# A change to a kernel

A Trainium2 kernel in raw Bass. Each change is traced through the code before it is run; then its result is given, and at the end why.

## The inputs

From the reference program:

~~~python
D_MODEL = 1024
BATCH = 1
SEQ = 1024
DEPTH = 1
CHUNK = 64
QBLOCK = 128
EPS = 1e-6
GLA_HEADS = 4
GLA_DK = 64
GLA_DV = 128
GLA_GATE_RANK = 16
GLA_GATE_NORMALIZER = 16.0
GLA_LOG_GATE_MIN = -1.0
MLA_HEADS = 8
MLA_Q_RANK = 256
MLA_KV_RANK = 128
MLA_NOPE = 64
MLA_ROPE = 32
MLA_V = 64
ROPE_BASE = 10000.0
GLA_QK_W = GLA_HEADS * GLA_DK
GLA_V_W = GLA_HEADS * GLA_DV
D_PROJ = 2 * GLA_QK_W + 2 * GLA_V_W + GLA_GATE_RANK + MLA_Q_RANK + MLA_KV_RANK + MLA_ROPE
D_MIX = GLA_V_W + MLA_HEADS * MLA_V
D_FF = 4 * D_MODEL
kernel_name = 'hymba_gla_mla_sqrelu_chunk_causal'
_drawn_inputs = setup_inputs
def setup_inputs(seed: int = 0) -> dict:
    key = jax.random.key(seed)
    ks = jax.random.split(key, 20)
    f32 = jnp.float32
    def w(k, shape, fan_in):
        return jax.random.normal(k, shape, f32) * fan_in ** -0.5
    def gain(k, shape):
        return 1.0 + 0.05 * jax.random.normal(k, shape, f32)
    x = jax.random.normal(ks[0], (BATCH, SEQ, D_MODEL), f32)
    offset = jax.random.randint(ks[1], (BATCH, 1), 0, 64, dtype=jnp.int32) * CHUNK
    positions = (offset + jnp.arange(SEQ, dtype=jnp.int32)[None, :]).astype(jnp.int32)
    return {
        'x': x,
        'positions': positions,
        'attn_norm': gain(ks[2], (DEPTH, D_MODEL)),
        'w_in': w(ks[3], (DEPTH, D_MODEL, D_PROJ), D_MODEL),
        'w_gate_up': w(ks[4], (DEPTH, GLA_GATE_RANK, GLA_QK_W), GLA_GATE_RANK),
        'b_gate': 0.1 * jax.random.normal(ks[5], (DEPTH, GLA_QK_W), f32),
        'gla_out_norm': gain(ks[6], (DEPTH, GLA_DV)),
        'q_a_norm': gain(ks[7], (DEPTH, MLA_Q_RANK)),
        'w_uq': w(ks[8], (DEPTH, MLA_Q_RANK, MLA_HEADS * (MLA_NOPE + MLA_ROPE)), MLA_Q_RANK),
        'kv_a_norm': gain(ks[9], (DEPTH, MLA_KV_RANK)),
        'w_ukv': w(ks[10], (DEPTH, MLA_KV_RANK, MLA_HEADS * (MLA_NOPE + MLA_V)), MLA_KV_RANK),
        'q_head_norm': gain(ks[11], (DEPTH, MLA_NOPE + MLA_ROPE)),
        'k_head_norm': gain(ks[12], (DEPTH, MLA_NOPE + MLA_ROPE)),
        'w_out': w(ks[13], (DEPTH, D_MIX, D_MODEL), D_MIX),
        'mlp_norm': gain(ks[14], (DEPTH, D_MODEL)),
        'w_up': w(ks[15], (DEPTH, D_MODEL, D_FF), D_MODEL),
        'w_down': w(ks[16], (DEPTH, D_FF, D_MODEL), D_FF),
    }
def setup_inputs(seed=0):
    import zlib
    import numpy as np
    out = dict(_drawn_inputs(seed))
    spreads = {}
    factors = {'b_gate': 15.71,
     'q_a_norm': 8.0,
     'kv_a_norm': 7.91,
     'q_head_norm': 8.0,
     'k_head_norm': 8.0,
     'w_gate_up': 7.217,
     'gla_out_norm': 8.0,
     'mlp_norm': 4.596}
    for name, (base, spread) in spreads.items():
        noise = np.random.default_rng([zlib.crc32(name.encode()), seed]).standard_normal(out[name].shape)
        drawn = base * np.exp(spread * noise) if base else spread * noise
        out[name] = jnp.asarray(drawn.astype(out[name].dtype))
    for name, factor in factors.items():
        out[name] = (out[name] * factor).astype(out[name].dtype)
    return out
~~~

## The kernel

This version passes the check below. Parts that the changes do not touch are left out, as marked.

~~~python
from contextlib import ExitStack
import concourse.bass as bass
from concourse import mybir
F32 = mybir.dt.float32
F32R = mybir.dt.float32r
I32 = mybir.dt.int32
ALU = mybir.AluOpType
ACT = mybir.ActivationFunctionType
AX = mybir.AxisListType
P = 128
T, D, FF = 1024, 1024, 4096
NB = T // P
KT = D // P
W = 512
NH = D // W
EPS = 1e-6
CHUNK = 64
GH, GDK, GDV, GR = 4, 64, 128, 16
GT = GH * GDK // P
GATE_NORM, LOG_GATE_MIN = 16.0, -1.0
MH, QR, KVR, NOPE, ROPE, MV = 8, 256, 128, 64, 32, 64
DQK = NOPE + ROPE
# ... lines 23 to 29 left out
RING = 4
SLICES = 10
FT = W // P
IN_GROUPS, OUT_GROUPS = 4, NH
UG = FF // W
UP_RING = 3
UW = W // 2
KP = KT // 2
# ... lines 38 to 47 left out
D_STEPS = PAIRS * len(PASSES)
# ... lines 49 to 51 left out
TWO_PI = 6.283185307179586
TWO_PI_A = 6.28125
# ... lines 54 to 59 stand in the diff
    x_d = x[0].rearrange("(b p) d -> b p d", p=P)
    out_d = out[0].rearrange("(b p) d -> b p d", p=P)
# ... lines 62 to 66 left out
    with ctx:
        ctx.enter_context(nc.allow_non_contiguous_dma(reason="gains and positions of a few KB, laid by partition"))
        def sem(name):
            return ctx.enter_context(nc.semaphore(name))
        base = -(-nc.sbuf_base // 64) * 64
        KB = 1024
        def at(name, shape, offset, dt=F32):
            return nc.alloc_sbuf_tensor_at(name, shape, dt, offset=base + offset)
        A, B, X, E, RAW, GB, C = 0, 64 * KB, 128 * KB, 160 * KB, 192 * KB, 200 * KB, 204 * KB
        a_hi = at("a_hi", [P, 2, KT, W], A, F32R)
        a_lo = at("a_lo", [P, 2, KT, W], A + 32 * KB, F32R)
        raw = at("raw", [P, RING, W], RAW)
        x0 = at("x0", [P, NB, D], X)
        gain = at("gain", [P, D], GB)
        wi_hi = at("wi_hi", [P, SLICES, W], B, F32R)
# ... lines 82 to 89 stand in the diff
        freq = at("freq", [P, HALF], 118 * KB)
        m_qk = at("m_qk", [P, 2, 2 * MH, DQK], 128 * KB)
        m_sq = at("m_sq", [P, 2 * MH, DQK], 140 * KB)
        m_rc = at("m_rc", [P, 2 * MH, 2, HALF], 158 * KB)
# ... lines 94 to 100 stand in the diff
        z_stage = at("z_stage", [P, 2, W], 170 * KB)
        zm = at("zm", [P, NB, ZM], 174 * KB)
        tanh_g = at("tanh_g", [P, W], 188 * KB)
        junk = at("junk", [P, QR], 118 * KB + 512)
        gqk = at("gqk", [P, 2, DQK], GB)
        gn = at("gn", [P, GDV], GB + 768)
        wgate = at("wgate", [GR, GH * GDK], GB + 1280)
# ... lines 108 to 130 left out
        up_raw = [at(f"up_raw{n}", [P, KT, UW], offset) for n, offset in enumerate((120 * KB, RAW, 64 * KB, 72 * KB))]
# ... lines 132 to 167 left out
        bg = small("bg", [P, GT])
        ga = small("ga", [P, 3])
# ... lines 170 to 182 left out
        ps = ctx.enter_context(nc.psum_tensor("ps", [P, 8, W], F32))
        def bank4(n, parts=P):
            return ps[0:parts, n, :].rearrange("p (h c) -> p h c", c=P)
        def a_block(tile, k, b):
            return tile[:, b // 4, k, b % 4 * P:(b % 4 + 1) * P]
        x_in = [sem(f"x_in{b}") for b in range(NB)]
        raw_in = [sem(f"raw_in{s}") for s in range(RING)]
# ... lines 190 to 196 stand in the diff
        gqk_ready = sem("gqk_ready")
        rope_arg, rope_ready = sem("rope_arg"), sem("rope_ready")
        slice_free = sem("slice_free")
        qkT_ready, qkT_out, gateT_ready, gateT_out = sem("qkT_ready"), sem("qkT_out"), sem("gateT_ready"), sem("gateT_out")
        logit_ready, logit_out, softplus_ready = sem("logit_ready"), sem("logit_out"), sem("softplus_ready")
# ... lines 202 to 206 left out
        ogT_ready, g_mix_hi, g_mix_lo, cum_ready = sem("ogT_ready"), sem("g_mix_hi"), sem("g_mix_lo"), sem("cum_ready")
        qf_ready = sem("qf_ready")
        c_ss_ready, c_rs_ready, c_ready = sem("c_ss_ready"), sem("c_rs_ready"), sem("c_ready")
        cT_ready, cT_out, qkv_ready, qkv_out = sem("cT_ready"), sem("cT_out"), sem("qkv_ready"), sem("qkv_out")
# ... lines 211 to 216 left out
        pn_ready = sem("pn_ready")
        pT_ready, pT_out, pT_out2, pv_done = sem("pT_ready"), sem("pT_out"), sem("pT_out2"), sem("pv_done")
# ... lines 219 to 232 stand in the diff
        block = ctx.enter_context(nc.Block())
        IDENT, FREQ, ONES = 1, 2, 3
        def raw_value(q, k):
# ... lines 236 to 241 stand in the diff
        UP_ORDER = ([(g, product) for g in range(2) for product in (P1, P2)]
                    + [(g, product) for g in range(UG) for product in range(7) if g >= 2 or product >= P5])
# ... lines 244 to 253 left out
            return (6 if g == 1 and product in (P1, P2) else BANK_OF[product]) + i
        ALL_T = 4 * NB // 2
# ... lines 256 to 262 stand in the diff
                    P7: two[:, 0:KP, :], P3: one[:, KP:KT, :], P4: two[:, KP:KT, :]}[product]
        def up_factor(product):
# ... lines 265 to 267 left out
            half, ks = {P1: (0, slice(0, KP)), P2: (0, slice(KP, KT)), P5: (1, slice(0, KP)), P3: (1, slice(KP, KT))}[product]
            return a_hi[:, half, ks, :], a_lo[:, half, ks, :]
        def t_place(n, b):
            cols = slice((b - NB // 2) * P, (b - NB // 2 + 1) * P)
# ... lines 272 to 279 left out
        def raw_right(t):
            return {P5: 2, P1: 1, P7: 2, P6: 1, P2: 1, P3: 2, P4: 0}[pass_of(t)]
        LEFT_STEPS = [t for t in range(D_STEPS) if raw_left(t)]
        RIGHT_STEPS = [t for t in range(D_STEPS) if raw_right(t)]
        def left_landed(t):
            n = LEFT_STEPS.index(t)
# ... lines 286 to 292 stand in the diff
        def right_raw(t, n):
            return r_raw[:, RIGHT_STEPS.index(t) % 4, n, :]
        def right_source(t):
            f = t % PAIRS
            return t_all[f // 4][:, f % 4, :] if pass_of(t) in (P5, P6, P4) else right_raw(t, 0)
# ... lines 298 to 305 left out
        def row_tile(q, k):
            return OUT_ORDER[k] if IN_GROUPS <= q < Q_UP else k
        START = [6, 8, 11, 13, 16, 18, 20, 22]
        LATENT_SUMS, LATENTS, LATENTS_T, HEADS, HEAD_SUMS, HEAD_NORMS = -1, 0, 1, 2, 3, 4
        HEADS_T_AT = [at_step + (6 if b < NB // 2 else 5) for b, at_step in enumerate(START)]
        def prep(s, stage):
# ... lines 312 to 318 stand in the diff
        BEHIND = 3
# ... lines 320 to 341 left out
        @block.sync
# ... lines 343 to 349 stand in the diff
                    piece(0, k, w_in_d[k, :, C_MLA:C_MLA + MLA_W])
                    sp.dma_start(raw[:, k % RING, MLA_W:ZM],
                                 w_in_d[k, :, C_GATE:C_GATE + GR]).then_inc(raw_in[k % RING], 16)
# ... lines 353 to 358 left out
            def queries(u):
                if u >= 2:
                    sp.wait_ge(s_ready, UNIT * (u - 1))
                p, half = divmod(u, 2)
# ... lines 363 to 375 left out
            def stores(s):
# ... lines 377 to 386 left out
                if b is not None:
                    blk = slice(b * P, (b + 1) * P)
                    sp.wait_ge(qT_out, b + 1)
                    sp.dma_start(q_d[:, :, blk].rearrange("h d t -> d h t"), q_stage[:, :, :]).then_inc(q_stored, 16)
                    sp.wait_ge(kT_out, b + 1)
                    sp.dma_start(k_d[:, :, blk].rearrange("h d t -> d h t"), k_stage[:, :, :]).then_inc(k_stored, 16)
                if s == HEADS_T_AT[-1]:
# ... lines 394 to 398 left out
                    for n in range(2):
                        half = slice(n * NB // 2, (n + 1) * NB // 2)
                        sp.dma_start(m_v[:, half, :], v_d[half].rearrange("b p n -> p b n")).then_inc(v_in[n], 16)
                    queries(1)
            for q in range(IN_GROUPS):
# ... lines 404 to 406 left out
                if q == 0:
                    sp.wait_ge(alo_done, 2 * NB)
                    sp.dma_start(m_uq[:, :, :], w_uq[0].rearrange("(k p) n -> p k n", p=P)).then_inc(mla_w_in, 16)
                    sp.dma_start(m_ukv[:, :], w_ukv[0]).then_inc(mla_w_in, 16)
# ... lines 411 to 438 left out
            def up_load(g, half):
                tile, landed, _ = up_buffer(g, half)
                sp.dma_start(tile[:, :, :], w_up_d[2 * g + half]).then_inc(landed, 16)
            sp.wait_ge(z_ready, NB * (IN_GROUPS + 1))
# ... lines 443 to 469 left out
            def w_tile(f, k, n):
                return w_down_d[2 * f + k, :, n * W:(n + 1) * W]
            def down_load(t):
                product, f = pass_of(t), t % PAIRS
                if product == P5:
                    if f >= 4:
                        sp.wait_ge(dlhi_done, t - 3)
                    if f in (4, 8, 12):
                        sp.wait_ge(part_ready, 2 * (turn_of(UG - 1, (P6, P7, P4)[f // 4 - 1]) + 1))
                    if f % 2 == 0 and f >= 10:
                        all_stored(f // 2 + 1)
                    sp.dma_start(s_all[f // 4][:, f % 4, :], h_d[HS1, f]).then_inc(s1_in[f % 4], 16)
                if raw_left(t):
# ... lines 483 to 487 left out
                    if product == P1 and f == 0:
                        for k in range(2):
                            sp.wait_ge(keep_stored[k], 16 * UG // 2)
                    sp.dma_start(l_raw[:, n % 4, :], h_d[kind, f]).then_inc(l_in[n % 4], 16)
                if raw_right(t):
                    n = RIGHT_STEPS.index(t)
                    if n >= 4:
                        sp.wait_ge(drlo_done, RIGHT_STEPS[n - 4] + 1)
# ... lines 496 to 502 stand in the diff
                    hidden_stores(max(g, 1), (0, 1))
                if g + 2 < UG:
# ... lines 505 to 510 left out
            sp.wait_ge(ulo_done, turn_of(UG - 2, P4) + 1)
# ... lines 512 to 514 left out
            sp.wait_ge(ulo_done, turn_of(UG - 1, P3) + 1)
# ... lines 516 to 530 left out
            def result_out(half, n, last_pass):
                for k in range(4):
                    b, cols = 4 * half + k, slice(n * W, (n + 1) * W)
                    sp.wait_ge(y_out, 4 * PASS[last_pass] + k + 1)
                    sp.dma_start(out_d[b, :, cols], xs[:, XPOS[b], cols]).then_inc(stored, 16)
# ... lines 536 to 545 left out
        def _(pool):
            steps = [0]
            def step(ins):
                steps[0] += 1
                ins.then_inc(pool_step, 1)
                pool.wait_ge(pool_step, steps[0])
# ... lines 552 to 554 left out
            def low_part(q, k):
                pool.wait_ge(whi_done, KT * q + k + 1)
                pool.tensor_tensor(w_lo[q % 2][:, row_tile(q, k), :], raw[:, k % RING, :], w_hi[q % 2][:, row_tile(q, k), :].bitcast(F32),
                                   ALU.subtract).then_inc(wlo_done, 1)
            def in_low_part(q, k):
                width = ZM if q == 0 else W
                n = KT * q + k
                pool.wait_ge(whi_done, n + 1)
                pool.tensor_tensor(wi_lo[:, n % SLICES, 0:width], raw[:, k % RING, 0:width],
                                   wi_hi[:, n % SLICES, 0:width].bitcast(F32), ALU.subtract).then_inc(wlo_done, 1)
# ... lines 565 to 575 left out
            pool.dma_start(bg[:, :], b_gate[0].rearrange("(t p) -> p t", p=P)).then_inc(consts_in, 16)
            x_rstd(2)
            pool.dma_start(ga[:, 0:2], q_a_norm[0].rearrange("(t p) -> p t", p=P)).then_inc(consts_in, 16)
            pool.dma_start(ga[:, 2:3], kv_a_norm[0].rearrange("(t p) -> p t", p=P)).then_inc(consts_in, 16)
# ... lines 580 to 587 left out
            pool.memset(ones[:, :], 1.0).then_inc(const_ready, 1)
# ... lines 589 to 593 left out
            def behind(s):
                if s == NB - 1:
                    pool.wait_ge(phase_in, 64)
                    pool.tensor_scalar(gqk[:, 0, :], gqk[:, 0, :], SCALE, None, ALU.mult).then_inc(gqk_ready, 1)
# ... lines 598 to 602 left out
                if b is not None:
# ... lines 604 to 608 left out
                    pool.tensor_copy(m_qk[:, b % 2, MH:2 * MH, NOPE:DQK],
                                     zm[:, b, QR + KVR:MLA_W].unsqueeze(1).broadcast_to([P, MH, ROPE])).then_inc(kpe_ready, 1)
                b = prep(s, HEAD_SUMS)
                if b is not None:
                    pool.wait_ge(h_ss_ready, b + 1)
                    rsqrt(h_rs[:, :], h_ss[:, :], 1.0, h_rs_ready)
            pool.wait_ge(wlo_done, KT)
            for q in range(IN_GROUPS):
# ... lines 617 to 623 stand in the diff
            pool.memset(state[:, :, :, :], 0.0).then_inc(sc_zero, 1)
            def decays(c):
                pool.wait_ge(qkT_out, c + 1)
                pool.wait_ge(g_exp, 4 * c + 3)
                pool.tensor_tensor(g_ke[:, c % 2, :, :], g_ke[:, c % 2, :, :], g_k[:, c % 2, :, :],
                                   ALU.mult).then_inc(ke_ready, 1)
                pool.wait_ge(g_exp, 4 * c + 4)
                pool.tensor_tensor(g_qf[:, c % 2, :, :], g_qf[:, c % 2, :, :], g_q[:, c % 2, :, :],
                                   ALU.mult).then_inc(qf_ready, 1)
# ... lines 633 to 635 left out
            def normalize(i):
# ... lines 637 to 639 left out
                pool.tensor_scalar(rows, rows, m_rden[:, i % NB:i % NB + 1], 1.0, ALU.mult, ALU.mult).then_inc(pn_ready, 1)
# ... lines 641 to 656 left out
            def t_low(pos, which):
                b = XORD[pos]
                for n in which:
# ... lines 660 to 662 left out
                    pool.tensor_tensor(lo, t_new[n][:, :, :], hi.bitcast(F32), ALU.subtract).then_inc(tlo_done, 1)
            def up_low(g, product):
                n = turn_of(g, product)
                pool.wait_ge(uhi_done, n + 1)
                pool.tensor_tensor(ua_lo[n % UP_RING][:, :, :], up_source(g, product), ua_hi[n % UP_RING][:, :, :].bitcast(F32),
                                   ALU.subtract).then_inc(ulo_done, 1)
# ... lines 669 to 683 left out
            for t in range(D_STEPS):
                pool.wait_ge(dlhi_done, t + 1)
                pool.tensor_tensor(slot(dl_lo, t), left_source(t), slot(dl_hi, t).bitcast(F32),
                                   ALU.subtract).then_inc(dllo_done, 1)
        @block.scalar
        def _(act):
            steps = [0]
            def step(ins):
                steps[0] += 1
                ins.then_inc(act_step, 1)
                act.wait_ge(act_step, steps[0])
            def copy(dst, src, scale=1.0):
                return act.activation(dst, src, ACT.Copy, scale=scale)
            def in_high_part(q, k):
                width = ZM if q == 0 else W
                n = KT * q + k
                act.wait_ge(raw_in[k % RING], raw_value(q, k))
# ... lines 701 to 706 left out
                copy(wi_hi[:, n % SLICES, 0:width], raw[:, k % RING, 0:width]).then_inc(whi_done, 1)
            def high_part(q, k):
                act.wait_ge(raw_in[k % RING], raw_value(q, k))
                copy(w_hi[q % 2][:, row_tile(q, k), :], raw[:, k % RING, :]).then_inc(whi_done, 1)
# ... lines 711 to 718 left out
            def norm_hi(r, b):
                for j in range(2):
                    n = 2 * (NB * r + b) + j
                    act.wait_ge(xT_ready, n + 1)
                    copy(a_block(a_hi, slice(4 * j, 4 * j + 4), b), bank4(4 + j)).then_inc(ahi_done, 1)
# ... lines 724 to 728 left out
            def behind(s):
                b = heads_T(s)
                if b is not None:
# ... lines 732 to 735 left out
                    copy(q_stage[:, 4:8, :], bank4(5, DQK)).then_inc(qT_out, 1)
# ... lines 737 to 744 left out
                b = prep(s, LATENTS_T)
                if b is not None:
                    if b == 0:
                        act.wait_ge(alo_done, 2 * NB)
# ... lines 749 to 756 stand in the diff
                        copy(zgateT[:, i * W:(i + 1) * W], ps[0:GR, 5 + i, :]).then_inc(gateT_out, 1)
                b = prep(s, HEADS)
                if b is not None:
# ... lines 760 to 775 left out
                    act.activation(m_sq[:, :, :], qk, ACT.Square, scale=float(DQK) ** -0.5).then_inc(sq_ready, 1)
                if s == NB:
                    act.wait_ge(rope_arg, 1)
                    act.activation(sin[:, :, :], sin[:, :, :], ACT.Sin).then_inc(rope_ready, 1)
# ... lines 780 to 786 stand in the diff
            x_load(1)
            x_square(0)
# ... lines 789 to 796 left out
            for b in range(NB):
# ... lines 798 to 804 left out
                    for k in range(2):
                        in_high_part(1, k)
# ... lines 807 to 812 stand in the diff
                    if q == 2:
                        act.wait_ge(z_ready, NB * q + b + 1)
                        if b >= 1:
                            act.wait_ge(z_out, NB * q + b)
                        act.activation(tanh_g[:, :], ps[:, (NB * q + b) % 3, :], ACT.Tanh, scale=0.5).then_inc(tanh_ready, 1)
                    if q + 1 < IN_GROUPS and b in (0, NB - 1):
# ... lines 819 to 821 left out
            def gla_exps(c):
# ... lines 823 to 826 left out
                copy(g_k[:, c % 2, :, :], bank4(7)[:, GT:2 * GT, :]).then_inc(qkT_out, 1)
# ... lines 828 to 836 left out
            def gla_mix_hi(c):
                act.wait_ge(ogT_ready, c + 1)
                copy(a_block(a_hi, slice(0, GH), c), bank4(7)).then_inc(g_mix_hi, 1)
            def gla(c, n):
                if n == 2 and c >= 1:
                    gla_mix_hi(c - 1)
                if n == 4 and c + 1 < NB:
                    act.wait_ge(keT_ready, c + 1)
                    act.wait_ge(sc_ready, 2 * c + 2)
                    copy(ke_tok[:, c, :], ps[:, 7, 2 * P:4 * P]).then_inc(keT_out, 1)
# ... lines 847 to 861 left out
            def pT_copy(i):
                if by_scalar(i):
# ... lines 864 to 866 left out
                    copy(m_pT[:, i % 3, 0:n, :], bank4(bank)[:, 0:n, :]).then_inc(pT_out, 1)
            def mla_mix_hi(p, half):
                act.wait_ge(pv_done, 8 * p + 4 * half + 4)
                copy(a_hi[:, half, GH + p, :], ps[:, 6, :]).then_inc(m_mix_hi, 1)
# ... lines 871 to 897 left out
            def x_high(pos):
                b = XORD[pos]
                for j in range(2):
                    half = slice(KP * j, KP * j + KP)
# ... lines 902 to 978 left out
            for t in range(D_STEPS):
# ... lines 980 to 998 left out
                copy(slot(dr_hi, t), right_source(t)).then_inc(drhi_done, 1)
        @block.vector
        def _(dve):
            steps = [0]
            def step(ins):
                steps[0] += 1
                ins.then_inc(dve_step, 1)
                dve.wait_ge(dve_step, steps[0])
            def stt(out_, in0, scalar, in1, op0, op1):
                return dve.scalar_tensor_tensor(out=out_, in0=in0, scalar=scalar, in1=in1, op0=op0, op1=op1)
            def norm_x(r, b, src, dst):
                dve.wait_ge(rstd_ready, NB * r + b + 1)
                stt(dst, src[:, b, :], rstd[:, r, b:b + 1], gain[:, :], ALU.mult, ALU.mult).then_inc(xn_ready, 1)
            def norm_lo(r, b):
                for j in range(2):
# ... lines 1014 to 1016 left out
                    dve.tensor_tensor(a_block(a_lo, four, b), bank4(4 + j),
                                      a_block(a_hi, four, b).bitcast(F32), ALU.subtract).then_inc(alo_done, 1)
# ... lines 1019 to 1038 left out
            def tile_out(s):
# ... lines 1040 to 1049 left out
                elif q == 2:
                    dve.wait_ge(phase_in, 64)
                    dve.wait_ge(tanh_ready, b + 1)
                    step(stt(z_stage[:, n % 2, :], tanh_g[:, :], 1.0, tile, ALU.add, ALU.mult))
# ... lines 1054 to 1060 stand in the diff
                dve.wait_ge(h_rs_ready, b + 1)
                step(dve.tensor_tensor(qk, qk, h_rs[:, :].unsqueeze(2).broadcast_to([P, 2 * MH, DQK]), ALU.mult))
                dve.wait_ge(gqk_ready, 1)
                for i in range(2):
                    part = qk[:, i * MH:(i + 1) * MH, :]
                    last = dve.tensor_tensor(part, part, gqk[:, i, :].unsqueeze(1).broadcast_to([P, MH, DQK]), ALU.mult)
# ... lines 1067 to 1070 left out
                s = sin[:, b, :].unsqueeze(1).unsqueeze(1).broadcast_to([P, 2 * MH, 2, HALF])
                dve.tensor_tensor(m_rc[:, :, :, :], pair, c, ALU.mult)
                step(dve.tensor_tensor(m_rs[:, :, :, :], pair, s, ALU.mult))
                dve.tensor_tensor(pair[:, :, 0, :], m_rc[:, :, 0, :], m_rs[:, :, 1, :], ALU.subtract)
                dve.tensor_tensor(pair[:, :, 1, :], m_rs[:, :, 0, :], m_rc[:, :, 1, :], ALU.add).then_inc(qk_ready, 1)
            def gate_sums(t):
# ... lines 1077 to 1087 stand in the diff
                if b is not None:
                    dve.wait_ge(headT_ready, 2 * b + 2)
                    if b >= 1:
                        dve.wait_ge(k_stored, 16 * b)
                    dve.tensor_copy(k_stage[:, 0:4, :], bank4(6, DQK))
                    dve.tensor_copy(k_stage[:, 4:8, :], bank4(7, DQK)).then_inc(kT_out, 1)
                b = prep(s, LATENTS)
                if b is not None:
                    dve.wait_ge(c_rs_ready, b + 1)
                    dve.tensor_scalar(zm[:, b, 0:QR], zm[:, b, 0:QR], c_rs[:, b, 0:1], None, ALU.mult)
                    dve.tensor_scalar(zm[:, b, QR:QR + KVR], zm[:, b, QR:QR + KVR], c_rs[:, b, 1:2], None,
                                      ALU.mult).then_inc(c_ready, 1)
                if s == LOGITS:
# ... lines 1101 to 1110 stand in the diff
                    if b >= 1:
                        dve.wait_ge(h_rs_ready, b)
                    dve.tensor_reduce(h_ss[:, :], m_sq[:, :, :], AX.X, ALU.add).then_inc(h_ss_ready, 1)
                b = prep(s, HEAD_NORMS)
                if b is not None:
                    head_norms(b)
            def first_low_part(k):
# ... lines 1118 to 1123 stand in the diff
                first_low_part(k)
            norm_lo(0, 0)
            norm_x(0, 1, x0, x0[:, 1, :])
            for k in range(RING, KT):
                first_low_part(k)
            for b in range(NB):
                if b + 2 < NB:
# ... lines 1131 to 1143 stand in the diff
                cum = g_cum[:, :, c * P:(c + 1) * P]
                if c >= 2:
                    dve.wait_ge(o_ready, c - 1)
                dve.tensor_tensor(g_qs[:, c % 2, :, :], cum, cum[:, :, CHUNK - 1:CHUNK].broadcast_to([P, GT, P]),
                                  ALU.subtract).then_inc(from_mid, 1)
                dve.tensor_tensor(g_ke[:, c % 2, :, :], cum[:, :, P - 1:P].broadcast_to([P, GT, P]), cum,
                                  ALU.subtract).then_inc(to_last, 1)
            def gla_decayed(c):
                dve.wait_ge(qkT_out, c + 1)
                dve.wait_ge(g_exp, 4 * c + 2)
                dve.tensor_tensor(g_qs[:, c % 2, :, :], g_qs[:, c % 2, :, :], g_q[:, c % 2, :, :], ALU.mult).then_inc(qs_ready, 1)
                dve.tensor_tensor(g_ks[:, c % 2, :, :], g_ks[:, c % 2, :, :], g_k[:, c % 2, :, :], ALU.mult).then_inc(qs_ready, 1)
            def gla_mask(c, odd):
# ... lines 1157 to 1161 left out
                dve.copy_predicated(sc[:, odd::2, :], causal[:, :].unsqueeze(1).broadcast_to([P, GT, P]),
                                    bank4(7)[:, 0:GT, :]).then_inc(sc_ready, 1)
# ... lines 1164 to 1177 left out
            def gla_sums(c):
# ... lines 1179 to 1181 left out
                dve.tensor_reduce(g_ss[:, :], osq[:, :, :], AX.X, ALU.add).then_inc(g_ss_ready, 1)
# ... lines 1183 to 1190 left out
            def gla_lo(c):
                heads = slice(0, GH)
                dve.wait_ge(g_mix_hi, c + 1)
                dve.tensor_tensor(a_block(a_lo, heads, c), bank4(7), a_block(a_hi, heads, c).bitcast(F32),
                                  ALU.subtract).then_inc(g_mix_lo, 1)
# ... lines 1196 to 1419 left out
            def down_low(t):
                dve.wait_ge(drhi_done, t + 1)
                tt(slot(dr_lo, t), right_source(t), slot(dr_hi, t).bitcast(F32), ALU.subtract).then_inc(drlo_done, 1)
# ... lines 1423 to 1450 left out
        def _(pe):
            def mm(dst, lhsT, rhs, start, stop, onto=False):
                return pe.matmul(dst, lhsT, rhs, start=start, stop=stop, skip_group_check=onto)
            def split_product(dst, hi, lo, rhs_hi, rhs_lo, first, last, onto=False):
                mm(dst, hi, rhs_hi, first, False, onto)
                mm(dst, hi, rhs_lo, False, False, onto)
                return mm(dst, lo, rhs_hi, False, last, onto)
# ... lines 1458 to 1466 left out
            def in_project(q, b, between=None):
# ... lines 1468 to 1471 left out
                for k in range(KT):
# ... lines 1473 to 1479 stand in the diff
                    if b == NB - 1 and k < KT - 1:
                        last.then_inc(slice_free, 1)
                last.then_inc(z_ready, 1)
            def project(q, pos, between=None):
                n = NB * q + pos
                b = pos if q == IN_GROUPS else XORD[pos]
# ... lines 1486 to 1488 left out
                for k in range(KT):
                    if between is not None and k == KT - 2:
                        between()
                    tile = row_tile(q, k)
                    if q == IN_GROUPS and tile == 0:
                        pe.wait_ge(g_mix_lo, b + 1)
# ... lines 1495 to 1501 stand in the diff
            def behind(s):
                b = heads_T(s)
                if b is not None:
                    pe.wait_ge(qk_ready, b + 1)
                    pe.wait_ge(qkv_out, min(b + 2, NB))
                    if b == 0:
                        pe.wait_ge(logit_out, 4)
# ... lines 1509 to 1511 left out
                    for i in range(2 * MH):
                        last = pe.transpose(bank4(4 + i // 4, DQK)[:, i % 4, :], m_qk[:, b % 2, i, :], ident[:, :])
                        if i % MH == MH - 1:
                            last.then_inc(headT_ready, 1)
                b = prep(s, LATENTS_T)
# ... lines 1517 to 1543 stand in the diff
                    pe.wait_ge(qkv_out, 1)
                    for b in range(NB):
                        last = pe.transpose(bank4(5 + b // 4, GR)[:, b % 4, :], zm[:, b, MLA_W:ZM], ident[:, :])
                    last.then_inc(gateT_ready, 1)
                if s == LOGITS:
# ... lines 1549 to 1618 left out
            def scores(i):
                h, b = STEPS[i]
                nk = (b + 1) * P
                before = before_in_banks(i)
# ... lines 1623 to 1629 stand in the diff
                    u = i // UNIT
                    pe.wait_ge(q_in[u % 2], 16 * (u // 2 + 1))
                    pe.wait_ge(k_in[u // 2 % 2], 32 * (u // 4 + 1))
                for c in range(0, nk, W):
                    n = min(W, nk - c)
                    last = mm(scores_at(i)[:, c:c + n], m_qT[i // UNIT % 2][:, h % 2, b % 4 * P:(b % 4 + 1) * P],
# ... lines 1636 to 1740 left out
            def up_product(g, product):
                n = turn_of(g, product)
                xh, xl = up_factor(product)
                for i in range(2):
                    up_ready(g, product, i)
                    cols = slice(i * P, (i + 1) * P)
# ... lines 1747 to 1795 left out
~~~

## The check

Each version is built for the chip and then run in the instruction-level simulator with its race detector on. The run must end, and the outputs must be finite and agree with the reference within bounds. A version can fail by a data race, a semaphore race, a deadlock, NaN or inf, wrong values, a read of memory that it has not written, or a refusal by the build. The simulator fills memory that was never written with NaN and refuses most reads of bytes that still belong to an earlier tile.

## Change 1, to the kernel above

~~~diff
--- before.py
+++ after.py
@@ -54,6 +54,7 @@
 TWO_PI_B = 0.0019350051879882812
 TWO_PI_C = TWO_PI - TWO_PI_A - TWO_PI_B
 ROUND = 12582912.0
+LEAST_LOGIT = 2.0 * GATE_NORM * LOG_GATE_MIN
 PI_SAFE = 3.1415925
 def layer(nc, x, positions, attn_norm, w_in, w_gate_up, b_gate, gla_out_norm, q_a_norm, w_uq,
           kv_a_norm, w_ukv, q_head_norm, k_head_norm, w_out, mlp_norm, w_up, w_down, out):
@@ -82,8 +83,7 @@
         wi_lo = at("wi_lo", [P, SLICES, W], B + 20 * KB, F32R)
         zqk = at("zqk", [P, NB, W], 104 * KB)
         g_cum = at("g_cum", [P, GT, T], 120 * KB)
-        g_log = at("g_log", [P, GT, T], 104 * KB)
-        zgateT = at("zgateT", [GR, T], 112 * KB)
+        zgateT = at("zgateT", [GR, T], 124 * KB)
         ones = at("ones", [P, P], 116 * KB)
         rk = at("rk", [P, NB, HALF], 117 * KB)
         rt = at("rt", [P, NB, HALF], 117 * KB + 512)
@@ -94,7 +94,12 @@
         m_rs = at("m_rs", [P, 2 * MH, 2, HALF], 190 * KB)
         m_uq = at("m_uq", [P, QR // P, MH * DQK], 146 * KB)
         m_ukv = at("m_ukv", [P, MH * (NOPE + MV)], 152 * KB)
-        m_cT = at("m_cT", [P, 3, P], 156 * KB)
+        m_uq_lo = at("m_uq_lo", [P, QR // P, MH * DQK], 146 * KB, F32R)
+        m_ukv_lo = at("m_ukv_lo", [P, MH * (NOPE + MV)], 152 * KB, F32R)
+        m_uq_hi = at("m_uq_hi", [P, QR // P, MH * DQK], 106 * KB, F32R)
+        m_ukv_hi = at("m_ukv_hi", [P, MH * (NOPE + MV)], 112 * KB, F32R)
+        c_hi = at("c_hi", [P, 3, P], 156 * KB, F32R)
+        c_lo = [at(f"c_lo{n}", [P, P], offset * KB // 2, F32R) for n, offset in enumerate((233, 239, 315))]
         q_stage = at("q_stage", [DQK, MH, P], 160 * KB)
         k_stage = at("k_stage", [DQK, MH, P], 164 * KB)
         v_stage = at("v_stage", [P, MH * MV], 168 * KB)
@@ -190,7 +195,8 @@
         gain_in, consts_in, phase_in, mla_w_in = sem("gain_in"), sem("consts_in"), sem("phase_in"), sem("mla_w_in")
         stored = sem("stored")
         const_ready, pool_step, dve_step, act_step = sem("const_ready"), sem("pool_step"), sem("dve_step"), sem("act_step")
-        whi_done, wlo_done = sem("whi_done"), sem("wlo_done")
+        whi_done, wlo_done, wlo_done2 = sem("whi_done"), sem("wlo_done"), sem("wlo_done2")
+        mla_hi, mla_lo, clo_done = sem("mla_hi"), sem("mla_lo"), sem("clo_done")
         ssq_ready, rstd_ready, xn_ready = sem("ssq_ready"), sem("rstd_ready"), sem("xn_ready")
         xT_ready, ahi_done, alo_done = sem("xT_ready"), sem("ahi_done"), sem("alo_done")
         z_ready, z_out = sem("z_ready"), sem("z_out")
@@ -219,14 +225,14 @@
         m_mix_hi, m_mix_lo = sem("m_mix_hi"), sem("m_mix_lo")
         xt_free, t_ready, thi_done, tlo_done = sem("xt_free"), sem("t_ready"), sem("thi_done"), sem("tlo_done")
         x2_stored = [sem(f"x2_stored{n}") for n in range(NB // 2)]
-        up_in = [sem(f"up_in{n}") for n in range(4)]
+        w_landed = [sem(f"w_landed{n}") for n in range(4)]
         sums_ready, uhi_done, ulo_done, part_ready = sem("sums_ready"), sem("uhi_done"), sem("ulo_done"), sem("part_ready")
         p1_out, p5_out, u2_ready, u3_ready = sem("p1_out"), sem("p5_out"), sem("u2_ready"), sem("u3_ready")
         c11_ready, stage_ready = sem("c11_ready"), sem("stage_ready")
         x12_out, x_own_out = sem("x12_out"), sem("x_own_out")
         stage_stored = [sem(f"stage_stored{n}") for n in range(STAGES)]
         keep_stored, pairs_ready = [sem(f"keep_stored{n}") for n in range(2)], sem("pairs_ready")
-        s1_in, l_in, r_in = ([sem(f"{name}{n}") for n in range(4)] for name in ("s1_in", "l_in", "r_in"))
+        s1_in, l_in = ([sem(f"{name}{n}") for n in range(4)] for name in ("s1_in", "l_in"))
         d_sum, dlhi_done, drhi_done, dllo_done, drlo_done = (sem(name) for name in
                                                               ("d_sum", "dlhi_done", "drhi_done", "dllo_done", "drlo_done"))
         tile_done, y_out = sem("tile_done"), sem("y_out")
@@ -236,6 +242,11 @@
             n = 2 * q + k // RING + 1
             return 16 * n + (16 * (k // RING + 1) if isinstance(q, int) and q == 0 else 32)
         Q_UP = IN_GROUPS + OUT_GROUPS
+        def low_by_vector(n):
+            return KT <= n < KT * IN_GROUPS and n % KT in (3, 5, 7)
+        def low_made(n):
+            of_vector = sum(low_by_vector(m) for m in range(n + 1))
+            return (wlo_done2, of_vector) if low_by_vector(n) else (wlo_done, n + 1 - of_vector)
         OUT_ORDER = [GH + i for i in range(MH // 2 - 1)] + list(range(GH)) + [KT - 1]
         N_SUMS = 4
         UP_PRODUCTS = 7 * UG
@@ -256,7 +267,7 @@
         def up_buffer(g, half):
             n = 2 * g + half
             buffer = (0, 2, 3, 1)[n % 4]
-            return up_raw[buffer], up_in[buffer], 16 * (n // 4 + 1)
+            return up_raw[buffer], w_landed[buffer], 16 * (n // 4 + 1)
         def up_source(g, product):
             one, two = up_buffer(g, 0)[0], up_buffer(g, 1)[0]
             return {P1: one[:, 0:KP, :], P2: one[:, KP:KT, :], P5: s_one[:, :, :], P6: one[:, 0:KP, :],
@@ -286,7 +297,7 @@
             return l_in[n % 4], 16 * (n // 4 + 1)
         def right_landed(t):
             n = RIGHT_STEPS.index(t)
-            return r_in[n % 4], 16 * sum(raw_right(u) for u in RIGHT_STEPS[n % 4:n + 1:4])
+            return w_landed[n % 4], 16 * (2 * UG // 4 + sum(raw_right(u) for u in RIGHT_STEPS[n % 4:n + 1:4]))
         def left_source(t):
             f = t % PAIRS
             return l_raw[:, LEFT_STEPS.index(t) % 4, :] if raw_left(t) else s_all[f // 4][:, f % 4, :]
@@ -312,7 +323,7 @@
             return START.index(s - stage) if s - stage in START else None
         def heads_T(s):
             return HEADS_T_AT.index(s) if s in HEADS_T_AT else None
-        GATE_T, LOGITS = NB + 1, NB + 3
+        GATE_T, LOGITS, GATE_SUMS = NB + 1, NB + 3, 3 * NB + 3
         ORDER = (0, 3, 1, 2), (4, 7, 5, 6)
         STEPS = [(2 * p + s, b) for p in range(MH // 2) for half in range(2) for b in ORDER[half] for s in range(2)]
         UNIT = NB
@@ -343,7 +354,7 @@
         def _(sp):
             def piece(q, k, src):
                 if not (isinstance(q, int) and q == 0 and k < RING):
-                    sp.wait_ge(wlo_done, KT * q + k - RING + 1)
+                    sp.wait_ge(*low_made(KT * q + k - RING))
                 sp.dma_start(raw[:, k % RING, 0:src.shape[-1]], src).then_inc(raw_in[k % RING], 16)
             def in_piece(q, k):
                 if q == 0:
@@ -496,7 +507,7 @@
                     tiles = {P5: ((0, 1), (0, 0)), P1: ((0, 0),), P7: ((1, 1), (0, 1)), P6: ((1, 1),), P2: ((1, 0),),
                              P3: ((1, 1), (1, 0))}[product]
                     for m, (k, half) in enumerate(tiles):
-                        sp.dma_start(right_raw(t, m), w_tile(f, k, half)).then_inc(r_in[n % 4], 16)
+                        sp.dma_start(right_raw(t, m), w_tile(f, k, half)).then_inc(w_landed[n % 4], 16)
             hidden_stores(0, (0, 1))
             for g in range(UG - 1):
                 if g != 1:
@@ -617,7 +628,8 @@
                 for b in range(NB):
                     if q + 1 < IN_GROUPS and b in (0, NB - 1):
                         for k in range(0, 2) if b == 0 else range(2, KT):
-                            in_low_part(q + 1, k)
+                            if not low_by_vector(KT * (q + 1) + k):
+                                in_low_part(q + 1, k)
                     behind(NB * q + b)
             pool.wait_ge(kT_out, NB)
             pool.memset(sc[:, :, :], 0.0).then_inc(sc_zero, 1)
@@ -749,8 +761,7 @@
                         act.wait_ge(consts_in, 64)
                     act.wait_ge(cT_ready, b + 1)
                     for i in range(3):
-                        last = copy(m_cT[:, i, :], ps[:, 3, i * P:(i + 1) * P], ga[:, i:i + 1])
-                    last.then_inc(cT_out, 1)
+                        copy(c_hi[:, i, :], ps[:, 3, i * P:(i + 1) * P], ga[:, i:i + 1]).then_inc(cT_out, 1)
                 if s == GATE_T:
                     act.wait_ge(gateT_ready, 1)
                     for i in range(2):
@@ -780,7 +791,6 @@
                     act.activation(cos[:, :, :], cos[:, :, :], ACT.Sin).then_inc(rope_ready, 1)
                 if s == LOGITS + 1:
                     act.wait_ge(logit_out, 2 * GT)
-                    step(act.activation(g_cum[:, :, :], g_log[:, :, :], ACT.Abs))
                     step(act.activation(g_cum[:, :, :], g_cum[:, :, :], ACT.Exp, scale=-1.0))
                 if s == LOGITS + 2:
                     act.activation(g_cum[:, :, :], g_cum[:, :, :], ACT.Ln, bias=1.0).then_inc(softplus_ready, 1)
@@ -807,6 +817,9 @@
                 if b == NB - 1:
                     for k in range(2, KT):
                         in_high_part(1, k)
+                    act.wait_ge(mla_w_in, 32)
+                    copy(m_uq_hi[:, :, :], m_uq[:, :, :]).then_inc(mla_hi, 1)
+                    copy(m_ukv_hi[:, :], m_ukv[:, :]).then_inc(mla_hi, 1)
                 behind(b)
             for q in range(1, IN_GROUPS):
                 for b in range(NB):
@@ -1054,7 +1067,6 @@
                     g4 = z_stage[:, n % 2, :].rearrange("p (h v) -> p h v", h=GH)
                     stt(g4, g4, 0.5, gn[:, :].unsqueeze(1).broadcast_to([P, GH, GDV]), ALU.mult, ALU.mult).then_inc(z_out, 1)
                 else:
-                    dve.wait_ge(cum_ready, GT)
                     dve.tensor_copy(zqk[:, b, :], tile).then_inc(z_out, 1)
             def head_norms(b):
                 qk = m_qk[:, b % 2, :, :]
@@ -1077,11 +1089,10 @@
                 dve.wait_ge(softplus_ready, 1)
                 if t == 0:
                     dve.wait_ge(const_ready, ONES)
-                step(stt(g_log[:, t, :], g_log[:, t, :], 0.0, g_cum[:, t, :], ALU.min, ALU.subtract))
-                step(dve.tensor_scalar(g_log[:, t, :], g_log[:, t, :], 1.0 / GATE_NORM, LOG_GATE_MIN, ALU.mult, ALU.max))
+                step(dve.tensor_scalar(g_cum[:, t, :], g_cum[:, t, :], -1.0 / GATE_NORM, LOG_GATE_MIN, ALU.mult, ALU.max))
                 for b in range(NB):
                     blk = slice(b * P, (b + 1) * P)
-                    last = dve.tensor_tensor_scan(g_cum[:, t, blk], ones[:, :], g_log[:, t, blk], 0.0, ALU.mult, ALU.add)
+                    last = dve.tensor_tensor_scan(g_cum[:, t, blk], ones[:, :], g_cum[:, t, blk], 0.0, ALU.mult, ALU.add)
                 last.then_inc(cum_ready, 1)
             def behind(s):
                 b = heads_T(s)
@@ -1101,10 +1112,17 @@
                     for n in range(2 * GT):
                         t, i = n // 2, n % 2
                         dve.wait_ge(logit_ready, n + 1)
-                        dve.tensor_scalar(g_log[:, t, i * W:(i + 1) * W], ps[:, 4 + n, :], bg[:, t:t + 1], None,
-                                          ALU.add).then_inc(logit_out, 1)
-                if s - 3 - LOGITS in range(GT):
-                    gate_sums(s - 3 - LOGITS)
+                        dve.tensor_scalar(g_cum[:, t, i * W:(i + 1) * W], ps[:, 4 + n, :], bg[:, t:t + 1], LEAST_LOGIT,
+                                          ALU.add, ALU.max).then_inc(logit_out, 1)
+                if s - GATE_SUMS in range(GT):
+                    gate_sums(s - GATE_SUMS)
+                b = prep(s, LATENTS_T)
+                if b is not None:
+                    for i in range(3):
+                        dve.wait_ge(cT_out, 3 * b + i + 1)
+                        last = stt(c_lo[i][:, :], ps[:, 3, i * P:(i + 1) * P], ga[:, i:i + 1], c_hi[:, i, :].bitcast(F32),
+                                   ALU.mult, ALU.subtract)
+                    last.then_inc(clo_done, 1)
                 b = prep(s, HEAD_SUMS)
                 if b is not None:
                     dve.wait_ge(sq_ready, b + 1)
@@ -1118,6 +1136,13 @@
                 dve.wait_ge(whi_done, k + 1)
                 dve.tensor_tensor(wi_lo[:, k, 0:ZM], raw[:, k % RING, 0:ZM], wi_hi[:, k, 0:ZM].bitcast(F32),
                                   ALU.subtract).then_inc(wlo_done, 1)
+            def in_low_parts(q):
+                for k in range(KT):
+                    n = KT * q + k
+                    if low_by_vector(n):
+                        dve.wait_ge(whi_done, n + 1)
+                        dve.tensor_tensor(wi_lo[:, n % SLICES, :], raw[:, k % RING, :], wi_hi[:, n % SLICES, :].bitcast(F32),
+                                          ALU.subtract).then_inc(wlo_done2, 1)
             dve.wait_ge(gain_in, 16)
             norm_x(0, 0, x0, x0[:, 0, :])
             for k in range(RING):
@@ -1131,13 +1156,22 @@
                     norm_x(0, b + 2, x0, x0[:, b + 2, :])
                 if b + 1 < NB:
                     norm_lo(0, b + 1)
+                if b == NB - 1:
+                    in_low_parts(1)
                 tile_out(b)
+                if b == NB - 1:
+                    dve.wait_ge(mla_hi, 1)
+                    dve.tensor_tensor(m_uq_lo[:, :, :], m_uq[:, :, :], m_uq_hi[:, :, :].bitcast(F32), ALU.subtract)
+                    dve.wait_ge(mla_hi, 2)
+                    dve.tensor_tensor(m_ukv_lo[:, :], m_ukv[:, :], m_ukv_hi[:, :].bitcast(F32), ALU.subtract).then_inc(mla_lo, 1)
                 behind(b)
                 if b == NB - 2:
                     rotary_turns()
                 if b == NB - 1:
                     rotary_angles()
             for s in range(NB, NB * IN_GROUPS - 1):
+                if s % NB == NB - 1:
+                    in_low_parts(s // NB + 1)
                 tile_out(s)
                 behind(s)
             def gla_decays(c):
@@ -1473,7 +1507,7 @@
                     if between is not None and k == KT // 2:
                         between()
                     if b == 0:
-                        pe.wait_ge(wlo_done, KT * q + k + 1)
+                        pe.wait_ge(*low_made(KT * q + k))
                     w = (KT * q + k) % SLICES
                     last = split_product(ps[:, n % 3, 0:width], a_block(a_hi, k, b), a_block(a_lo, k, b),
                                          wi_hi[:, w, 0:width], wi_lo[:, w, 0:width], k == 0, k == KT - 1)
@@ -1495,7 +1529,7 @@
                     if q == IN_GROUPS and tile == KT - 1:
                         pe.wait_ge(m_mix_lo, MH - 1 if b < NB // 2 else MH)
                     if b == 0:
-                        pe.wait_ge(wlo_done, KT * q + k + 1)
+                        pe.wait_ge(*low_made(KT * q + k))
                     last = split_product(ps[:, n % 4, :], a_block(a_hi, tile, b), a_block(a_lo, tile, b),
                                          w_hi[q % 2][:, tile, :], w_lo[q % 2][:, tile, :], k == 0, k == KT - 1)
                 last.then_inc(z_ready, 1)
@@ -1517,27 +1551,30 @@
                 if b is not None:
                     pe.wait_ge(c_ready, b + 1)
                     if b >= 1:
-                        pe.wait_ge(cT_out, b)
+                        pe.wait_ge(clo_done, b)
                     for i in range(3):
                         last = pe.transpose(ps[:, 3, i * P:(i + 1) * P], zm[:, b, i * P:(i + 1) * P], ident[:, :])
                     last.then_inc(cT_ready, 1)
                 b = prep(s, HEADS)
                 if b is not None:
                     if b == 0:
-                        pe.wait_ge(mla_w_in, 32)
+                        pe.wait_ge(mla_lo, 1)
                         pe.wait_ge(alo_done, 2 * NB)
                         pe.wait_ge(ssq_ready, NB)
                     elif b == 1:
                         pe.wait_ge(gateT_out, 2)
                     else:
                         pe.wait_ge(kT_out, b - 1)
-                    pe.wait_ge(cT_out, b + 1)
+                    pe.wait_ge(clo_done, b + 1)
                     for j in range(2):
+                        cols = slice(4 * j * DQK, 4 * (j + 1) * DQK)
                         for i in range(QR // P):
-                            mm(ps[:, 4 + j, 0:4 * DQK], m_cT[:, i, :], m_uq[:, i, 4 * j * DQK:4 * (j + 1) * DQK],
-                               i == 0, i == QR // P - 1)
+                            split_product(ps[:, 4 + j, 0:4 * DQK], c_hi[:, i, :], c_lo[i][:, :], m_uq_hi[:, i, cols],
+                                          m_uq_lo[:, i, cols], i == 0, i == QR // P - 1)
                     for j in range(2):
-                        last = mm(ps[:, 6 + j, :], m_cT[:, 2, :], m_ukv[:, j * W:(j + 1) * W], True, True)
+                        cols = slice(j * W, (j + 1) * W)
+                        last = split_product(ps[:, 6 + j, :], c_hi[:, 2, :], c_lo[2][:, :], m_ukv_hi[:, cols],
+                                             m_ukv_lo[:, cols], True, True)
                     last.then_inc(qkv_ready, 1)
                 if s == GATE_T:
                     pe.wait_ge(z_out, NB)
@@ -1623,7 +1660,7 @@
                 if before is not None:
                     pe.wait_ge(p_ready, before + 1)
                 elif i == 0:
-                    pe.wait_ge(cT_out, NB)
+                    pe.wait_ge(clo_done, NB)
                 else:
                     pe.wait_ge(z_out, NB * IN_GROUPS - 3 + i)
                 if i % UNIT == 0:
~~~

### Trace

1. Hunks in order.
- `LEAST_LOGIT` = 2·16·(−1) = −32.
- `g_log` removed; `zgateT` moves 112 KB → 124 KB.
- `m_cT` replaced by `c_hi` (156 KB) and three `c_lo`. New `m_uq_lo` and `m_ukv_lo` at the offsets of `m_uq` and `m_ukv`; `m_uq_hi` at 106 KB, `m_ukv_hi` at 112 KB.
- New semaphores `wlo_done2`, `mla_hi`, `mla_lo`, `clo_done`; `up_in` and `r_in` merge into `w_landed`.
- `low_by_vector`, `low_made`; `up_buffer` and `right_landed` use `w_landed`.
- `GATE_SUMS` = 27.
- SP `piece` waits through `low_made`; right tiles increment `w_landed`.
- Pool skips the low parts with k in 3, 5, 7.
- ACT writes `c_hi` with three `cT_out` increments, loses `Abs`, copies the MLA high parts.
- DVE loses the `cum_ready` wait before `zqk`, gates in place in `g_cum`, gains `c_lo`, `in_low_parts` and the MLA low parts.
- PE waits through `low_made`, `clo_done`, `mla_lo`; split products into banks 4–7.

2. Counts of `low_made`. Vector pieces are n = 11, 13, 15, 19, 21, 23, 27, 29, 31. n=7 gives (`wlo_done`, 8); n=10 gives 11; n=11 gives (`wlo_done2`, 1); n=12 gives (`wlo_done`, 12), made of 8 for q=0 and Pool's k=0,1,2,4. n=31 gives (`wlo_done2`, 9); n=32 gives 33−9 = 24, after 8+15 = 23 earlier increments. `piece` formerly waited for n−4+1 and now asks `low_made(n−4)`, the same piece. After the first 8, only Pool increments `wlo_done`, behind `pool.wait_ge(wlo_done, KT)`.

3. Can `in_low_parts` close a cycle? At s=7 DVE waits `whi_done` 12, 14, 16 before `tile_out(7)`. Piece 15 needs `low_made(11)`, which DVE gives first; pieces 12–14 need Pool's 8–10. ACT's slot wait is left out (701–706); `slice_free` comes from tile 7, whose bank 7%3 = 1 needs `z_out` of earlier tiles, already issued. Tile 15 uses bank 0 and follows tile 12 likewise. ACT's high parts at b=7 precede `behind(7)`, so they do not need DVE's `behind(7)`. No cycle appears.

4. `w_landed`. UG = 8 gives 16 up loads, four per buffer, so each semaphore ends the up phase at 64. `right_landed` adds 16·(2·8//4) = 64, which matches. Do right loads start while up loads are in flight? SP passes `sp.wait_ge(ulo_done, turn_of(UG - 1, P3) + 1)`, after both halves of g=7 were consumed. The calls of `down_load` are left out, so their place against that wait is not printed.

5. Bytes of the new tiles. `m_uq_hi` is 2·768·4 = 6144 B, 106–112 KB; `m_ukv_hi` is 4096 B, 112–116 KB, up to `ones`. `c_hi` covers 156–157.5 KB. `c_lo` sit at 116.5–117, 119.5–120 and 157.5–158 KB. `ones` ends at 116.5, `rk` starts at 117, `junk` covers 118.5–119.5, `m_rc` starts at 158. All three fit in gaps among the printed tiles.

6. `zqk` spans 104–120 KB, block b at 104+2b. It overlaps the MLA high parts, `c_lo[0]`, `c_lo[1]` and `ones`. When is block b written, and when are those last read? The `else` branch serves q=3, since `cum_ready` was produced at s=14, 15 in the old code and q=2 is the gate branch; q=1's branch is left out. So block b is written at s=24+b. HEADS for b=7 runs at s = 22+2 = 24. Block 0 (104–106 KB) is clear of `m_uq_hi`, which explains the 106 KB offset. Block 1 (106–108 KB) is written at s=25, and `tile_out(25)` reads tile 25 of PE, issued after PE's `behind(24)` if PE calls `behind(s)` before projection s+1; that loop is left out. The Trainium skill, "TensorE: Matmul & The Clock Gate", states that matmuls start and finish in program order, so `z_ready` for tile 25 then covers the HEADS reads.

7. `ones` against `zqk` block 6 (116–118 KB). `gate_sums` runs at s=27, 28; block 6 is written at s=30 or later by DVE. The scan of t=1 at s=28 reads `ones` and increments `cum_ready`, which the `zqk` copy no longer waits on. Between them DVE runs `head_norms`? HEAD_NORMS for b=7 is at s=26, earlier. `step` waits in `gate_sums(1)` precede the scans. This is a write after a read on one engine, two tiles later; any ordering through `z_ready` needs PE to have waited for the scans, for instance through a later `z_out` of DVE. Tile 30 reuses bank 0 of tile 27, whose `z_out` precedes both scans. The loop ends at s=30, `range(NB, NB * IN_GROUPS - 1)`, so `tile_out(30)` writes block 6 with no printed semaphore after the scans. The passing code has same-engine writes after reads, for example `pair` halves, but there behind a `step`. The pair stays open as a same-queue overwrite.

8. `zgateT` at 124–128 KB now aliases `g_cum[:, 1, :]` on partitions 0–15 (`g_cum` is 120–128 KB). ACT writes it at s=9. PE reads it at LOGITS = 11 for logits n=0..3, with t = n//2 and i = n%2. DVE writes `g_cum[:, 1, 0:W]` (124–126 KB) at n=2 after `logit_ready` 3. That half is `zgateT[:, 0:W]`, read by n=0 and n=2, both finished. n=3 writes the second half after `logit_ready` 4, its last reader. The PE lines are left out, but the indices pair exactly. `up_raw[0]` at 120 KB is much later.

9. Bank 3. ACT copies `ps[:, 3, i*P:(i+1)*P]` for i=0,1,2, each incrementing `cT_out`. DVE runs `dve.wait_ge(cT_out, 3 * b + i + 1)` inside its loop. For b=0, i=0 it waits for 1 and reads columns 0–127 of bank 3 on all 128 partitions, while ACT's copies i=1 and i=2 of the same bank are not yet known complete. ACT waits on nothing from DVE between them. The Trainium skill, "PSUM — Partial Sum Buffer", states that two engines on one bank and quadrant collide, read against read and at disjoint columns included. Only i=2, waiting for 3b+3, is clear. This first occurs at s = 6+1 = 7 and repeats for every b.

10. In-place low parts: `m_uq_lo` overwrites `m_uq` after `mla_hi`, which ACT raises after its read; `mla_lo` on the last op releases PE. The name `m_uq_lo` is written before PE reads it.

11. Gate values. With z clamped at −32, exp(32) ≈ 7.9e13 is finite in fp32; ln(1+e^32)/−16 = −2, clamped to −1 as the reference gate is. The Trainium skill does not say what range `Ln` accepts. The scan reads and writes the same block element by element.

12. Weighing. Counts, offsets and the gate arithmetic close. Step 7 is a possible same-engine overwrite late in the phase. Step 9 is an unordered ACT and DVE access to bank 3 on every schedule, met at s=7, before anything else found. The forecast is a PSUM bank conflict reported as a data race.

Verdict before the run: it fails with a data race (chance of passing: 30 in 100).

### Result

The version failed with a data race.

~~~text
PsumBankConflict: PSUM bank conflict (core 0): DVE READ(ps) and the earlier Activation READ(ps) both use PSUM bank 3, partitions 0-31, and nothing orders them: the earlier instruction is Activation instruction #56 and engine DVE is only synchronized with Activation instructions through #54.
Prior Instruction I-2119 : ACT Activation out=[dt.float32r@c_hi_73_set+256:[[384, 128], [1, 128]]] in=[dt.float32@ps_set+1792:[[4096, 128], [1, 128]], 0, dt.float32@ga_170_set+2:[[3, 128], [1, 1]], 0] func=ActivationFunctionType.Copy  update:S[cT_out]++1
Current Instruction I-3913 : DVE TensorScalarPtr wait:S[cT_out]>=1 out=[dt.float32r@c_lo0_74_set:[[128, 128], [1, 128]]] in=[dt.float32@ps_set+1536:[[4096, 128], [1, 128]], dt.float32@ga_170_set:[[3, 128], [1, 1]], dt.float32@c_hi_73_set:[[384, 128], [1, 128]]] op0=AluOpType.mult reverse0=False op1=AluOpType.subtract reverse1=False apply_transpose=False is_tensor_scalar_addr=False is_scalar_tensor_tensor=True is_tensor_tensor_scan=False negate_second_output=False 
~~~

## Trying a fix

Step 9 found it. The DVE read at `ps_set+1536` waits `cT_out>=1`, covering Activation only through #54. Prior #56 reads `ps_set+1792`, the i=2 copy, also in bank 3. The first low part must wait for all three copies, `3 * b + 3`.

~~~diff
--- before.py
+++ after.py
@@ -1119,6 +1119,6 @@
                 b = prep(s, LATENTS_T)
                 if b is not None:
+                    dve.wait_ge(cT_out, 3 * b + 3)
                     for i in range(3):
-                        dve.wait_ge(cT_out, 3 * b + i + 1)
                         last = stt(c_lo[i][:, :], ps[:, 3, i * P:(i + 1) * P], ga[:, i:i + 1], c_hi[:, i, :].bitcast(F32),
                                    ALU.mult, ALU.subtract)
~~~

All three ACT reads of bank 3 now precede the first DVE read, and PE refills the bank only after `clo_done`. The three increments per block make the count exact, and ACT's copies of a block wait for nothing from that block's DVE loop, so no cycle is added. The main remaining risk is step 7: `zqk` block 6 overwrites `ones` after the scans on the same engine with no printed wait. In-order reads make a report there unlikely. Chance of passing: 80 in 100.

The patched version failed with a data race.

~~~text
RaceCondition: Single-core race (core 0)
WRITE(zqk_56) without proper synchronization with prior op READ(ones_59) which is DVE instruction #252, but this WRITE is only synchronized with DVE instructions through #244.
Prior Instruction I-4280 : DVE TensorScalarPtr out=[dt.float32@g_cum_57_set+1920:[[2048, 128], [1, 128]]] in=[dt.float32@ones_59_set:[[128, 128], [1, 128]], 0, dt.float32@g_cum_57_set+1920:[[2048, 128], [1, 128]]] op0=AluOpType.mult reverse0=False op1=AluOpType.add reverse1=False apply_transpose=False is_tensor_scalar_addr=False is_scalar_tensor_tensor=True is_tensor_tensor_scan=True negate_second_output=False  update:S[cum_ready]++1
Current Instruction I-4284 : DVE TensorCopy wait:S[z_ready]>=31 out=[dt.float32@zqk_56_set+3072:[[4096, 128], [1, 512]]] in=[dt.float32@ps_set:[[4096, 128], [1, 512]]]  update:S[z_out]++1
~~~

### A second try, on top of the first

The PSUM conflict is gone; the case that step 7 left open now shows. The current write starts at `zqk`+3072, which is 6·512, so block 6 at 104+12 = 116 KB, over `ones`. Its `z_ready>=31` makes it tile 30. The prior DVE #252 is the last scan of `gate_sums(1)`, at s=28: it writes `g_cum`+1920 = 1024+7·128 and raises `cum_ready`. DVE is synchronized only through #244, before the eight scans of t=1. The change moved `gate_sums` to s=27 and 28 and dropped `dve.wait_ge(cum_ready, GT)`. That wait must return, but not at tile 24, where DVE would wait for its own later scans. From block 6 on they precede it. `gla_decays` reads the scanned `g_cum` with no such wait printed, and needs the same ordering.

~~~diff
--- before.py
+++ after.py
@@ -1068,4 +1068,6 @@
                     stt(g4, g4, 0.5, gn[:, :].unsqueeze(1).broadcast_to([P, GH, GDV]), ALU.mult, ALU.mult).then_inc(z_out, 1)
                 else:
+                    if b >= NB - 2:
+                        dve.wait_ge(cum_ready, GT)
                     dve.tensor_copy(zqk[:, b, :], tile).then_inc(z_out, 1)
             def head_norms(b):
~~~

Tiles 30 and 31 follow both `gate_sums` calls in DVE order, so `cum_ready` can reach `GT` = 2 without help from a later tile and no deadlock arises. The wait orders all scans before `ones` is overwritten; a `gla_decays` after tile 30 is covered too. Blocks 0 to 5 end at 116 KB, below `ones`. What stays open is a further fault in the left-out lines, such as the range of `Ln`, or in later loads. Chance of passing: 84 in 100.

The patched version passed the check.

The run confirms both waits together; the middle run showed the bank conflict gone, and the patched version was not run on a chip. It cures both faults, giving up the overlap of DVE's first two low parts with ACT's later copies. "In-order reads make a report there unlikely" was false: that report came. The call for tile 31 and the calls of `gla_decays` are left out, and no run tested the wait for `gla_decays` alone.

## Why change 1 failed

Bank 3: the deciding rule is in the Trainium skill, "PSUM — Partial Sum Buffer": two engines on one bank and 32-partition quadrant collide, read against read and at disjoint columns included. Before the change ACT drew all three copies, and no printed DVE line read these transposes. A chip would be harmed whenever the reads overlap in time (not run): the page gives `PSUM_COLLISION`, status 1004, and mostly wrong read data.

`ones`: as the second run shows, the check does not take queue order alone between a DVE read and a later DVE overwrite of the same bytes; it wants a wait from which the read's completion follows, or an explicit drain, between them. No run shows that a chip would overwrite `ones` before the scans have read it. Before the change the scans ran at s=14 and 15, and each `zqk` copy waited for `cum_ready`.

The trace in hindsight. Step 9 decided the first run. Step 7 left the second fault open: it found that no printed semaphore orders block 6 after the scans, and the second run reported that overwrite. The weighing in step 12 called it only possible; it was a fault that the check reports. Step 5 is false where it puts all three `c_lo` in gaps among the printed tiles: `c_lo[0]` and `c_lo[1]` lie inside `zqk`, as step 6 says, and `c_lo[2]` lies inside `x0`, which covers 128–160 KB. Step 4's clause that both halves of g=7 were consumed is not shown by the wait it quotes: `up_source` gives P3 a part of `one`, P4 reads `two`, and the order of the products is left out.

Steps 3, 4, 6 and 8 rested on left-out lines: ACT's slot wait, the calls of `down_load`, PE's loop order and the logit matmuls. Step 6 inferred q=3 for the `else` branch; the second message bears this out for tile 30. The patch leaves the left-out lines alone, so the simulator accepted them in the patched version, as it did the `Ln` range doubted in step 11; that settles nothing about the chip.

To carry over. When a change lets a second engine access a PSUM bank that another engine uses, check that all accesses of the two to one bank and quadrant are ordered, reads against reads and disjoint columns included. When a change drops a wait, look for every pair of accesses that it ordered, overwrites after reads and reads after writes, those on one engine included.
